# A change to a kernel

A Trainium2 kernel in raw Bass. Each change is traced through the code before it is run; then its result is given, and at the end why.

## The inputs

From the reference program:

~~~python
D_MODEL = 1024
BATCH = 1
SEQ = 256
DEPTH = 2
DEC_BATCH = 8
DEC_SEQ = 8
PAST_LEN = 256
PAGE_SIZE = 128
N_META = 16
N_A_LAYERS = DEPTH // 2
N_B_LAYERS = DEPTH - N_A_LAYERS
RWKV_HEAD = 64
RWKV_HEADS = D_MODEL // RWKV_HEAD
DECAY_LORA = 64
AAA_LORA = 64
GATE_LORA = 128
LNX_EPS = 64e-5
DIFF_HEAD = 64
DIFF_HEADS = D_MODEL // (2 * DIFF_HEAD)
QK_WIDTH = 2 * DIFF_HEADS * DIFF_HEAD
V_WIDTH = DIFF_HEADS * 2 * DIFF_HEAD
Q_BLOCK = 128
SUBLN_EPS = 1e-5
N_EXPERTS = 16
N_GROUPS = 4
EXPERTS_PER_GROUP = N_EXPERTS // N_GROUPS
TOPK_GROUPS = 1
TOP_K = 2
D_EXPERT = 512
LN_EPS = 1e-5
DEEPNORM_ALPHA = (2 * DEPTH) ** 0.25
DEEPNORM_BETA = (8 * DEPTH) ** -0.25
kernel_name = 'yoco_rwkv7_diffattn_grouped_moe_step'
~~~

The reference program's inputs, by name, type and shape:

~~~text
x_prompt: float32 [1, 256, 1024]
x_sample: float32 [8, 8, 1024]
cache_k: float32 [20, 128, 16, 64]
cache_v: float32 [20, 128, 8, 128]
page_table: int32 [8, 2]
state_wkv: float32 [8, 1, 16, 64, 64]
state_shift: float32 [8, 1, 1024]
meta_tokens: float32 [16, 1024]
rwkv_mix: float32 [1, 6, 1024]
rwkv_w_rkv: float32 [1, 3, 1024, 1024]
rwkv_decay_w0: float32 [1, 1024]
rwkv_decay_w1: float32 [1, 1024, 64]
rwkv_decay_w2: float32 [1, 64, 1024]
rwkv_a_w0: float32 [1, 1024]
rwkv_a_w1: float32 [1, 1024, 64]
rwkv_a_w2: float32 [1, 64, 1024]
rwkv_g_w1: float32 [1, 1024, 128]
rwkv_g_w2: float32 [1, 128, 1024]
rwkv_kk_ka: float32 [1, 2, 1024]
rwkv_r_k: float32 [1, 16, 64]
rwkv_lnx: float32 [1, 2, 1024]
rwkv_w_out: float32 [1, 1024, 1024]
w_kv_shared: float32 [1024, 2048]
diff_w_q: float32 [1, 1024, 1024]
diff_lambda: float32 [1, 4, 64]
diff_subln: float32 [1, 128]
diff_w_out: float32 [1, 1024, 1024]
router_w: float32 [1024, 16]
router_b: float32 [16]
moe_w_gate: float32 [2, 16, 1024, 512]
moe_w_up: float32 [2, 16, 1024, 512]
moe_w_down: float32 [2, 16, 512, 1024]
post_ln: float32 [2, 2, 2, 1024]
~~~

## The kernel

This version passes the check below. Parts that the changes do not touch are left out, as marked.

~~~python
from contextlib import ExitStack
import math
import numpy as np
import concourse.bass as bass
from concourse import mybir
ALU = mybir.AluOpType
ACT = mybir.ActivationFunctionType
AX = mybir.AxisListType.X
F32 = mybir.dt.float32
BF = mybir.dt.bfloat16
I32 = mybir.dt.int32
U32 = mybir.dt.uint32
FR = mybir.dt.float32r
P = 128
D = 1024
NC = D // P
N_META, SEQ = 16, 256
TP = N_META + SEQ
SB, SS = 8, 8
TS = SB * SS
T = TP + TS
# ... lines 22 to 26 left out
LEVELS = [3] + [max(w - 1, 1).bit_length() for _, w in ORDER[1:]]
NH = 8
PAGE, NPG = 128, 2
E_, G_, F_ = 16, 4, 512
NF = F_ // P
PAIRS = E_ // 2
SLOTS = 64
CAP = 128
NBLK = 1 + -(-(T - SLOTS) // CAP)
NOV = E_ * (NBLK - 1)
QUAD = 4 * SLOTS
# ... lines 38 to 43 stand in the diff
LI = 0.8 - 0.6 * math.exp(-0.3)
BIG = 1e30
TOK = [(0, 128), (128, 128), (256, T - 256)]
TAIL = TP - 2 * P
UNITS = TAIL // SS + SB
# ... lines 49 to 51 left out
L_RKV, L_WO, L_MOE0, L_KV, L_Q, L_DO, L_MOE1 = 0, 6, 8, 56, 60, 62, 64
CHAINS = {
    "stage_mm": (("xt_mm", 6), ("par_mm", 1), ("lora_mm", 1), ("kks_mm", 1), ("gl_mm", 1), ("kk_mm", 8), ("lz_mm", 16),
                 ("nat_in_mm", 8), ("qs_mm", 2), ("ss_mm", 8), ("wkvs_mm", 8), ("g_mm", 2), ("ma_mm", 4), ("bn_mm", 2),
                 ("va_mm", 1), ("mb_mm", 2), ("bt_mm", 4), ("vb_mm", 1), ("gu_mm", 1), ("gr_mm", 4), ("gv_mm", 3),
# ... lines 57 to 67 stand in the diff
    "l_pe": (("l_mm", NCH), ("p_av", 2 * NH)),
    "u_dve": (("u_ready", NCH), ("p_nb", 2 * NH)),
    "lx_dve": (("lx_ready", NCH), ("p_am", 2 * NH)),
    "sub_act": (("sl_sqa", 4), ("sl_sa", 1), ("sl_sqb", 2), ("sl_s", 1)),
}
SHARED = {stage: (name, sum(k for _, k in chain[:i])) for name, chain in CHAINS.items()
          for i, (stage, _) in enumerate(chain)}
OVER = {
# ... lines 76 to 78 left out
    "sp": (("o_weights", 48),),
}
def after(stage, n):
    return n + (SHARED[stage][1] if stage in SHARED else 0)
# ... lines 83 to 126 left out
def build(nc, I, O, const, at):
    ctx = ExitStack()
    with ctx:
        sems = {}
        def S(name):
            name = SHARED.get(name, (name, 0))[0]
            if name not in sems:
                sems[name] = ctx.enter_context(nc.semaphore(name))
            return sems[name]
        A = ctx.enter_context(nc.sbuf_tensor("arena", [P, ARENA], F32))
        ps = ctx.enter_context(nc.psum_tensor("ps", [P, 8, 512], F32))
# ... lines 138 to 155 left out
        def slot(n):
            o = seventh if slot_no(n) == NSLOT else slot_no(n) * SLOT
            return A[:, o:o + SLOT]
# ... lines 159 to 169 left out
        YT = cut(3 * D)
        xT = chan(YT[:, 0:NC * T])
        YT = YT.rearrange("p (t n) -> p t n", t=3)
        c0 = at["maskp"][0]
        common = cut(c0)
# ... lines 175 to 181 left out
        ident, ones, bones = cst("ident"), cst("ones"), cst("bones")
        eps_ln, eps_lnx = common[:, at["eps"][0]:at["eps"][0] + 1], common[:, at["eps"][0] + 1:at["eps"][0] + 2]
# ... lines 184 to 233 left out
        GB = A[:, base:base + 2 * D].rearrange("p (k n) -> p k n", k=2)
        SG = [nc.alloc_sbuf_tensor_at("sg0", [P, T], FR, offset=arena_at + 4 * (base + 2 * D))[:, :]]
# ... lines 236 to 250 left out
        YY = [[exact(f"yy0_{part}", D)[0][:, :] for part in ("hi", "lo")],
# ... lines 252 to 277 left out
        lsum = [cut(8) for _ in range(5)]
# ... lines 279 to 348 left out
        PW = [[split_at(f"pw{j}_{i}", D, o + 2 * D * i) for i in range(2)]
              for j, o in enumerate((lora_at, base + 5 * NC * T, base + 5 * NC * T + 4 * D))]
        PX = [[split_at(f"px{j}_{i}", half, o + 2 * half * i) for i in range(2)]
# ... lines 352 to 359 left out
        def bank(b, n=512):
            return ps[:, b, 0:n]
        def gather_bank(q, i):
            return (0, 1, 4, 5)[i] if q % 4 == 0 else i % 2
# ... lines 364 to 369 stand in the diff
        def prime(eng, who):
            eng.sem_inc(S("o_" + who), 1)
# ... lines 372 to 379 left out
        def over(stage, n, k):
            for who, stages in OVER.items():
                at_ = 1
                for name, adds in stages:
# ... lines 384 to 386 left out
        def overflow(eng, l, who, block, before, after_all, start=None):
            adds = sum(a for _, a in OVER[who])
            def skip(k, n):
                eng.wait_ge(S("o_" + who), adds * n + 1)
                eng.sem_inc(S("o_" + who), adds * k)
# ... lines 392 to 410 left out
            return x[0:n, t, :].rearrange("t (k p) -> t p k", k=NC)[:, 64 * hf:64 * hf + 64, :]
        def eights(n, t, hf):
# ... lines 413 to 418 stand in the diff
            return [(t, hf) for hf in range(2) for t in range(3)]
        def wide(n, k):
# ... lines 421 to 424 left out
        def wait(eng, sem, value):
            if isinstance(value, int) and value <= 0:
                return
            eng.wait_ge(sem, value)
        @block.sync
        def _(sp):
            prime(sp, "sp")
            def load(n, src):
                sp.dma_start(w_in(n) if src.shape[0] == D else w_down(n),
                             src.rearrange("(k p) n -> p k n", p=P)).then_inc(S(f"w_full{slot_no(n)}"), 16)
            def ld(dst, src, name):
                sp.dma_start(dst, src).then_inc(S(name), 16)
# ... lines 437 to 443 left out
            for i, w in enumerate((1, 0, 2)):
                for j in range(2):
                    if 2 * i + j == 5:
                        sp.wait_ge(S("rkv_mm"), 4)
                    if i == j == 0:
                        sp.dma_start(w_in(L_RKV)[:, :, P:512], first_cols[:, :, P:512]).then_inc(S("w_full0"), 16)
# ... lines 450 to 452 left out
            for h in range(2):
                if h == 0:
                    sp.wait_ge(S("wkvs_mm"), after("wkvs_mm", 8))
                else:
                    sp.wait_ge(S("st_mm"), NCH - 2)
# ... lines 458 to 460 left out
            sp.wait_ge(S("out_wkvs0"), 64)
            sp.wait_ge(S("out_wkvs1"), 64)
            def experts(layer, n0):
                wg, wu, wd = I["moe_w_gate"][layer], I["moe_w_up"][layer], I["moe_w_down"][layer]
                def fetch(n, expert, k, sem, half=slice(0, SLOT)):
                    src = (wg, wu, wd)[k][bass.ds(expert, 1)].rearrange("a (p k) n -> p (a k n)", p=P)
                    sp.dma_start(slot(n)[:, half], src[:, half]).then_inc(sem, 16)
                def more_blocks():
                    sp.wait_ge(S("route_ready"), layer + 1)
                    def before():
                        sp.wait_ge(S("down_mm"), 2 * (PAIRS * (layer + 1) - 1))
                    def block(i, b, n):
                        sp.wait_ge(*over("o_sel", n, 0))
                        for k in range(3):
                            fetch(n0 + 6 * (PAIRS - 1) + 3 + k, i, k, S("o_sp"))
                    def after_all():
                        sp.wait_ge(*over("o_add", NOV * (layer + 1) - 1, 6))
                    overflow(sp, layer, "sp", block, before, after_all)
                def free(i, half):
                    if i == NSLOT:
                        if half == 0:
                            sp.wait_ge(S("tile_mm"), 3 * (layer + 1))
                    elif i > NSLOT:
                        j, k = (i - NSLOT - 1) // 6, (i - NSLOT - 1) % 6 // 2
                        sp.wait_ge(S(("gate_mm", "up_mm", "down_mm")[k]), 2 * (PAIRS * layer + j) + 1 + half)
                    elif half == 0:
                        if layer == 0 and i == 0:
                            sp.wait_ge(S("z_ready"), after("z_ready", 8))
                        if layer == 0 and i in (1, 2):
                            sp.wait_ge(S("pw_lo"), 8)
                        if layer == 0 and i == 3:
                            sp.wait_ge(S("wkvp_mm"), after("wkvp_mm", 1))
                        if layer == 1 and i < 4:
                            sp.wait_ge(S("s_av"), UNITS - SB + max((5, 6, 8, 7)[0 if i < 2 else 2:i + 1]))
                        if layer == 1 and i >= 4:
                            sp.wait_ge(S("pw_lo"), 40)
                for j in range(PAIRS):
                    for k in range(3):
                        if j == PAIRS - 1 and k == 1:
                            more_blocks()
                        for e, half in ((0, 0), (1, 0), (0, 1), (1, 1)) if j == 0 or (j, k) == (PAIRS - 1, 2) else ((0, 0), (0, 1), (1, 0), (1, 1)):
# ... lines 502 to 510 left out
                            fetch(n0 + i, 2 * j + e, k, S(f"w_{('full', 'rest')[half]}{slot_no(n0 + i)}"),
                                  slice(half * (SLOT // 2), (half + 1) * (SLOT // 2)))
            experts(0, L_MOE0)
            wkv = I["w_kv_shared"]
            for j in range(6):
                if j % 2 == 0:
                    sp.wait_ge(S(("gate_mm", "up_mm", "down_mm")[j // 2]), 2 * PAIRS)
# ... lines 518 to 521 left out
            for j in range(2):
                if j == 0:
                    sp.wait_ge(S("out_ktm"), 64)
                else:
                    sp.wait_ge(S("p_sc"), after("p_sc", 2 * NH))
# ... lines 527 to 538 stand in the diff
                pool.dma_start(dst, src).then_inc(S(name), 16)
            cd = I["const"]
            xrow = A[:, base:base + 3 * D].rearrange("p (t n) -> p t n", t=3)
            ld(xrow[0:N_META, 0, :], I["meta_tokens"], "in_rows0")
            ld(xrow[0:16, 2, :], xp_rows[2 * P - N_META:SEQ, :], "in_rows2")
# ... lines 544 to 587 left out
            pool.wait_ge(S("wkvp_ready"), after("wkvp_ready", 1))
# ... lines 589 to 591 left out
            pool.wait_ge(S("sc_mm"), added(0, 2, 6))
            gains(0, 1)
            pool.wait_ge(S("ln_x"), 6)
# ... lines 595 to 661 left out
        def _(pe):
            prime(pe, "pe")
            def mm(out, lhsT, rhs, start=True, stop=True):
                return pe.matmul(out, lhsT, rhs, start=start, stop=stop)
# ... lines 666 to 1000 left out
            def out_proj(place, m0, x0, aside):
                aside(-1)
                for k in range(NC):
# ... lines 1004 to 1007 left out
                    for t, (t0, n) in enumerate(TOK):
# ... lines 1009 to 1014 left out
                        if place == 1 and k == 0 and t == 2:
                            pe.wait_ge(S("z2_ready"), after("z2_ready", 4))
# ... lines 1017 to 1024 left out
            def rows_of(g):
# ... lines 1026 to 1029 left out
                if g >= 4:
                    pe.wait_ge(S("ktm_ready" if g < 12 else "vtm_ready"),
# ... lines 1032 to 1059 left out
            def more_block(n0, n):
# ... lines 1061 to 1089 left out
                for t, (t0, k) in enumerate(TOK):
# ... lines 1091 to 1094 left out
            def scatter(l, s, first=0, end=6):
                g = PAIRS * l + TURNS[s][-1]
                pe.wait_ge(S("sg_ready"), g + 1)
                for i, (t, hf) in list(enumerate(parts(s)))[first:end]:
                    t0, k = TOK[t]
# ... lines 1100 to 1110 stand in the diff
                if j:
                    pe.wait_ge(S("xga_ready"), 2 * q + 2)
                    pe.wait_ge(S("xgb_ready"), 2 * q + 2)
                wait(pe, S("ht_ready"), g)
                for k, name in enumerate(("gate_mm", "up_mm")):
                    if k == 1:
                        wait(pe, S("sg_ready"), g)
                        if j == PAIRS - 1:
                            scatter(l, 3, 0, 3)
# ... lines 1120 to 1158 left out
                wait(pe, S("yh_ready"), 2 * g)
                wait(pe, S("yl_ready"), 2 * g)
# ... lines 1161 to 1182 left out
            def experts(l, n0):
                def turn(t):
                    t0, n = TOK[t]
                    pe.wait_ge(S("ln_m"), 6 * l + t + 1)
# ... lines 1187 to 1208 left out
                if l == 0:
                    pe.wait_ge(S("wkvp_ready"), after("wkvp_ready", 1))
                mm(ps[:, 7, 96:128], ones, sums2).then_inc(S("rt_pe"), 1)
# ... lines 1212 to 1228 left out
                for n, (h, t) in enumerate(FIRST):
                    if h == 0:
                        pe.wait_ge(S("sel_ready"), 12 * l + (0, 2, 1).index(t) + 1)
                        pe.wait_ge(S("xtm_hi"), 3 * l + (0, 2, 1).index(t) + 1)
                    else:
                        pe.wait_ge(S("xtm_lo"), 3 * l + (0, 2, 1).index(t) + 1)
                    for i in range(4):
                        gather(4 * l, i, FIRST[n:n + 1])
                for j in range(PAIRS):
                    if j == PAIRS - 1:
                        def before():
# ... lines 1240 to 1259 stand in the diff
            pe.wait_ge(S("masks_ready"), 1)
            units = [(t, h) for t in range(2) for h in range(NH)]
# ... lines 1262 to 1271 left out
            def turn(u):
# ... lines 1273 to 1276 left out
                else:
                    pe.wait_ge(S("vtm_ready"), after("vtm_ready", 8))
# ... lines 1279 to 1281 left out
            def values(u):
# ... lines 1283 to 1286 left out
                if u < 2:
                    pe.wait_ge(S("vtm_ready"), after("vtm_ready", 8))
# ... lines 1289 to 1306 left out
            def unit_scores(i):
# ... lines 1308 to 1321 left out
                rows = [slice(32 * r, 32 * r + 32) for r in range(4)]
# ... lines 1323 to 1341 left out
            def unit_values(i):
# ... lines 1343 to 1346 left out
                wait(pe, S("s_oev"), i)
                if i == 0:
                    pe.wait_ge(S("p_oev"), NU)
                    pe.wait_ge(S("vtm_ready"), after("vtm_ready", 8))
# ... lines 1351 to 1364 left out
            def head_squares(part):
# ... lines 1366 to 1370 left out
                m.then_inc(S("sl_mm"), 1)
# ... lines 1372 to 1397 left out
            pe.wait_ge(S("sr_ready"), after("sr_ready", 1))
            def scale(c, b):
                q = tiles[c % 4]
                mm(bank(b, T), nconst[q, 64 + P * (c // 4):64 + P * (c // 4) + P], anorm[q, :]).then_inc(S("sr_mm"), 1)
            def scales(k):
# ... lines 1403 to 1405 left out
                elif k < 2:
                    for c in (4 + 2 * k, 5 + 2 * k):
                        pe.wait_ge(S("z2_ready"), after("z2_ready", c if k else c - 3))
# ... lines 1409 to 1414 stand in the diff
            def f(out, in_, func, **k):
                return act.activation(out, in_, func, **k)
            def copy(out, in_):
                return act.copy(out, in_)
            def ld(dst, src, name):
                act.dma_start(dst, src).then_inc(S(name), 16)
# ... lines 1421 to 1424 left out
            ld(common[:, 0:P], cd[:, 0:P], "in_ident")
# ... lines 1426 to 1435 left out
            def rw_hi(n):
# ... lines 1437 to 1443 left out
                f(PWR[n % 2][0][:, :].rearrange("p (k n) -> p k n", k=NC), w_in(b)[:, :, P * (n % 4):P * (n % 4) + P],
                  ACT.Copy).then_inc(S("rw_hi"), 1)
# ... lines 1446 to 1460 left out
            def factors(k, part):
                t0, w = ORDER[k]
                sums = T3[:, :, t0:t0 + w] if k else T3S
                if part == 0:
                    wait(act, S("ops_ready"), k)
# ... lines 1466 to 1471 left out
                    else:
                        wait(act, S("st_ready"), k - 3)
# ... lines 1474 to 1486 left out
            def by_sequence(b):
# ... lines 1488 to 1494 left out
                f(SAVB[b % 2], SAV[0], ACT.Identity, scale=rc("bm")[:, b:b + 1]).then_inc(S("savb_ready"), 1)
# ... lines 1496 to 1537 left out
            def rx_hi(i):
                if i:
                    act.wait_ge(S("rkv_mm"), 8 * i)
                for k in range(NC):
                    act.wait_ge(S("mix_ready"), after("mix_ready", 8 * i + k + 1))
                    f(rx_part(i, 0, k), (T1, T2, T3)[i][:, k, :], ACT.Copy).then_inc(S("rx_hi"), 1)
            rx_hi(0)
            for n in range(24):
# ... lines 1546 to 1558 left out
                if n == 10:
                    act.wait_ge(S("kks_mm"), after("kks_mm", 1))
                    f(knorm, bank(5, T), ACT.Sqrt).then_inc(S("kks_ev"), 1)
# ... lines 1562 to 1569 left out
                if n >= 21 and n < 23:
                    factors(0, n - 21)
            for k in range(NCH):
# ... lines 1573 to 1579 stand in the diff
                  ).then_inc(S("ln_sd"), 1)
            def more_block(l, n):
                act.wait_ge(*over("o_gather", n, 1))
                for c in range(NC):
                    m = f(oXg[:, c, :], ps[:, c // 4, P * (c % 4):P * (c % 4) + P], ACT.Identity,
# ... lines 1585 to 1589 left out
                f(oHT, bank(2), ACT.Copy)
                f(oSG, bank(3, T), ACT.Copy)
                f(gsl, ps[:, 3, 400:401], ACT.Copy).then_inc(S("o_act"), 1)
                act.wait_ge(*over("o_down", n, 1))
                act.wait_ge(*over("o_ht", n, 1))
                f(oYY, ps[:, 4:6, :].rearrange("p b n -> p (b n)"), ACT.Identity, scale=gsl).then_inc(S("o_act"), 1)
            def gathered(q, i):
                act.wait_ge(S("xg_mm"), 4 * q + i + 1)
                for c in (2 * i, 2 * i + 1):
                    m = f(Xg[q % 2][:, c, :], ps[:, gather_bank(q, i), QUAD * (c % 2):QUAD * (c % 2) + QUAD], ACT.Identity,
                          scale=turn_gb[q // 4][0][:, c:c + 1], bias=turn_gb[q // 4][1][:, c:c + 1])
                m.then_inc(S("xga_ready"), 1)
            def pair(l, j):
                g, q = PAIRS * l + j, (PAIRS * l + j) // 2
                act.wait_ge(S("gate_mm"), 2 * g + 2)
                wait(act, S("turn_mm"), g)
                f(HS, bank(2), ACT.Silu).then_inc(S("hs_ready"), 1)
                if j < 2 or j % 2 and j < PAIRS - 2:
# ... lines 1608 to 1610 left out
                act.wait_ge(S("sgt_mm"), g + 1)
                f(SG[ROWS[j]], bank(3, T), ACT.Copy)
# ... lines 1613 to 1618 stand in the diff
                    f(YY[ROWS[j]][0][:, 512 * hf:512 * hf + 512], bank(4 + hf), ACT.Identity, scale=gsl).then_inc(S("yh_ready"), 1)
            def normed_copy(l, t):
                n = TOK[t][1]
                if l == 0 and t == 0:
                    act.wait_ge(S("out_wkvp"), 32)
                if t < 2:
                    act.wait_ge(S("ln_x"), 6 * l + 2)
                    act.wait_ge(S("nt_mm"), 14 * l + 2 * t + 2)
                    f(YT[0:n, t, :], YT[0:n, t, :], ACT.Identity, scale=lsum[4][0:n, t:t + 1], bias=lsum[4][0:n, 4 + t:5 + t])
                    act.drain()
                else:
                    act.wait_ge(S("ln_x"), 6 * l + 3)
                f(XTM[0][t][0:n, :].rearrange("t (k p) -> t p k", k=NC), YT[0:n, t, :].rearrange("t (p k) -> t p k", k=NC),
                  ACT.Copy).then_inc(S("xtm_hi"), 1)
# ... lines 1633 to 1636 left out
            def experts(l, n0):
# ... lines 1638 to 1644 left out
                f(lsum[3][:, 7:8], eps_ln, ACT.Sigmoid)
# ... lines 1646 to 1651 left out
                for j in range(PAIRS):
                    if j == PAIRS - 1:
# ... lines 1654 to 1659 stand in the diff
                    act.wait_ge(S(f"w_full{slot_no(n)}"), landed(n))
                wait(act, S("proj_mm"), co - 1)
                f(PW[1][co % 2][0][:, :].rearrange("p (k n) -> p k n", k=NC),
                  w_in(n)[:, :, P * (co % 4):P * (co % 4) + P], ACT.Copy).then_inc(S("pw_hi"), 1)
            def wide_hi(place, l, n0, k):
# ... lines 1665 to 1671 left out
                wait(act, S("step_mm"), 7 * l + k - 1 if k >= 2 else 0)
                f(PW[2 * place][k % 2][0][:, :].rearrange("p (s n) -> p s n", s=2), wide(n0, k), ACT.Copy).then_inc(S("pw_hi"), 1)
            def px_hi(place, X, c):
                f(x_part(place, 0, c), X[:, c, :], ACT.Copy).then_inc(S("px_hi"), 1)
# ... lines 1676 to 1687 left out
            f(gnorm[:, 0:256], ps[:, 6, 0:256], ACT.Sqrt, scale=1.0 / N, bias=eps_lnx).then_inc(S("sd_a"), 1)
# ... lines 1689 to 1694 left out
            f(gnorm[:, 256:T], ps[:, 6, 256:T], ACT.Sqrt, scale=1.0 / N, bias=eps_lnx).then_inc(S("sd_b"), 1)
            for i in range(3):
                act.wait_ge(S("bt_mm"), after("bt_mm", i + 2))
                copy(rT[:, 3 + i, :], bank((2, 1, 3)[i], T)).then_inc(S("bu_ev"), 1)
            act.wait_ge(S("gu_mm"), after("gu_mm", 1))
            copy(T1[:, 2, :], bank(0, T)).then_inc(S("gu_ev"), 1)
            for c in range(2):
                act.wait_ge(S("gv_mm"), after("gv_mm", c + 1))
                copy(rT[:, 6 + c, :], bank(2 - c, T)).then_inc(S("gv_ev"), 1)
            for c in range(2):
                act.wait_ge(S("z_ready"), after("z_ready", c + 1))
                px_hi(0, T3, c)
                if c == 0:
                    act.wait_ge(S("gv_mm"), after("gv_mm", 3))
                    copy(T1[:, 3, :], bank(3, T)).then_inc(S("gv_ev"), 1)
# ... lines 1710 to 1712 left out
                act.wait_ge(S("z_ready"), after("z_ready", c + 1))
                px_hi(0, T3, c)
# ... lines 1715 to 1721 stand in the diff
                if c % 2 == 0:
                    act.wait_ge(S("nt_mm"), 6 + c + 1)
                    f(aKT[:, c, :], bank(c, T), ACT.Identity, scale=plv[0][1][0][:, c:c + 1], bias=plv[0][1][1][:, c:c + 1])
# ... lines 1725 to 1758 left out
            def weights(u):
# ... lines 1760 to 1763 left out
                for j in range(2):
                    f(PP[u % 3][:, j, 0:P * t + P], ps[:, 2 * (u % 2) + j, 0:P * t + P], ACT.Exp, scale=0.125,
                      bias=st4[u % 2][:, j:j + 1], accum_out=st4[u % 2][:, 2 + j:3 + j]).then_inc(S("p_exp"), 1)
# ... lines 1767 to 1770 left out
            def unit_weights(i):
# ... lines 1772 to 1775 left out
                f(PS[i % 2][:, 0:nk], ps[:, SCB[i], 0:nk], ACT.Exp, scale=0.125, bias=st4[i % 2][:, 0:1],
                  accum_out=st4[i % 2][:, 2:3]).then_inc(S("s_exp"), 1)
# ... lines 1778 to 1787 left out
            for i in range(UNITS):
                b = i + 2 - TAIL // SS
                for hf in range(2):
                    if i + 2 < UNITS:
                        act.wait_ge(S("kt_mm"), 4 * b + hf + 1)
                        wait(act, S("s_sc"), i + 1 if b >= 2 else 0)
# ... lines 1794 to 1803 left out
                if i == UNITS - 1:
                    act.wait_ge(S("sl_mm"), after("sl_mm", 1))
                    f(anorm[:, 0:256], ps[:, 0, 0:256], ACT.Sqrt, scale=1.0 / P, bias=eps_ln).then_inc(S("sl_sa"), 1)
# ... lines 1807 to 1816 left out
            act.wait_ge(S("sl_mm"), after("sl_mm", 2))
            f(anorm[:, 256:T], ps[:, 0, 256:T], ACT.Sqrt, scale=1.0 / P, bias=eps_ln).then_inc(S("sl_s"), 1)
            for c in range(NC):
                act.wait_ge(S("z2_ready"), after("z2_ready", c + 1))
                px_hi(1, aOT, c)
                if c % 2:
                    wide_hi(1, 1, L_DO, (c + 1) // 2)
# ... lines 1824 to 1831 stand in the diff
            tt, tsc, stt, cp = dve.tensor_tensor, dve.tensor_scalar, dve.scalar_tensor_tensor, dve.tensor_copy
            def differences(hf):
                h = slice(4 * hf, 4 * hf + 4)
                if hf:
                    dve.wait_ge(S("diff_ready"), after("diff_ready", 1))
                tsc(sgT[:, h, 0:1], xT[:, h, 0:1], -1.0, None, ALU.mult)
                tt(sgT[:, h, TP:T:SS], ssT.rearrange("p (b c) -> p c b", c=NC)[:, h, :], xT[:, h, TP:T:SS], ALU.subtract)
                dve.drain()
            for i, t in enumerate((1, 0, 2)):
                t0, n = TOK[t]
# ... lines 1842 to 1872 left out
            def scales():
# ... lines 1874 to 1876 left out
                dve.reciprocal(knorm, knorm).then_inc(S("kk_scale"), 1)
            def directions(v):
                for r in range(4):
                    c = 4 * v + r
                    dve.wait_ge(S("kk_mm"), after("kk_mm", c + 1))
                    stt(KK[:, c, :], kT_[:, c, :], kk0[:, c:c + 1], bank(4 + r, T), ALU.mult, ALU.mult).then_inc(S("kk_ready"), 1)
# ... lines 1883 to 1891 left out
            def operands(k, part):
# ... lines 1893 to 1896 left out
                if part == 1:
                    dve.wait_ge(S("ex_ready"), 3 * k + 3)
                    wait(dve, S("o_mm"), k - 2)
# ... lines 1900 to 1903 left out
                if part == 2:
                    wait(dve, S("gh_mm"), 2 * k)
# ... lines 1906 to 2048 left out
            def scaled(c):
# ... lines 2050 to 2054 left out
                stt(sgT[:, c, :], sgT[:, c, :], lnx0[:, c:c + 1], bank(b, T), ALU.mult, ALU.mult).then_inc(S("y_read"), 1)
# ... lines 2056 to 2108 left out
            def total(i, t):
                n = TOK[t][1]
                dve.drain()
                tsc(lsum[1][0:n, t:t + 1], lsum[0][0:n, 2 * t:2 * t + 1], lsum[0][0:n, 2 * t + 1:2 * t + 2], -1.0 / D,
                    ALU.add, ALU.mult).then_inc(S("ln_m"), 1)
            def residual(l, t):
                n = TOK[t][1]
                if l == 0 and t == 0:
                    dve.wait_ge(S("in_rest"), 80)
                dve.wait_ge(S("tile_mm"), 3 * l + t + 1)
                for hf in range(2):
                    h = slice(512 * hf, 512 * hf + 512)
                    stt(YT[0:n, t, h], YT[0:n, t, h], ALPHA, ps[0:n, 2 * t + hf, :], ALU.mult, ALU.add,
                        accum_out=lsum[0][0:n, 2 * t + hf:2 * t + hf + 1])
# ... lines 2123 to 2129 stand in the diff
                n = TOK[t][1]
                deviation(i, t)
                tsc(YT[0:n, t, :], YT[0:n, t, :], lsum[1][0:n, t:t + 1], lsum[4][0:n, t:t + 1], ALU.add, ALU.mult
                    ).then_inc(S("ln_x"), 1)
            def with_gains(t, factor):
                n = TOK[t][1]
                stt(YT[0:n, t, :], YT[0:n, t, :], factor, GB[0:n, 0, :], ALU.mult, ALU.mult)
                dve.drain()
                return stt(YT[0:n, t, :], GB[0:n, 1, :], factor, YT[0:n, t, :], ALU.mult, ALU.add)
            def pick(i):
# ... lines 2140 to 2142 left out
                tsc(rkp, rkp, float(CAP - SLOTS), None, ALU.add)
            def more_block(i, b, n):
# ... lines 2145 to 2151 left out
                for t in range(3):
                    for hf in range(2):
                        k, h = TOK[t][1], slice(512 * hf, 512 * hf + 512)
                        dve.wait_ge(*over("o_scatter", n, 2 * t + hf + 1))
                        tt(YT[0:k, t, h], YT[0:k, t, h], ps[0:k, 6 + hf, :], ALU.add).then_inc(S("o_dve"), 1)
            def four(x, q):
                return x[:, :, 4 * (q % 4):4 * (q % 4) + 4].unsqueeze(3).to_broadcast([P, 3, 4, SLOTS])
            def select(q):
                wait(dve, S("sgt_mm"), 2 * (q - 1))
# ... lines 2161 to 2165 left out
            def gathered(q, i):
                dve.wait_ge(S("xg_mm"), 4 * q + i + 1)
                for c in (2 * i, 2 * i + 1):
                    m = tsc(Xg[q % 2][:, c, :], ps[:, gather_bank(q, i), QUAD * (c % 2):QUAD * (c % 2) + QUAD], turn_gb[q // 4][0][:, c:c + 1],
                            turn_gb[q // 4][1][:, c:c + 1], ALU.mult, ALU.add)
                m.then_inc(S("xgb_ready"), 1)
            def adds(l, s, first=0, end=6):
# ... lines 2173 to 2185 stand in the diff
                    select(q + 1)
                if j == PAIRS - 1:
                    adds(l, 3, 0, 3)
# ... lines 2189 to 2192 left out
                if j == PAIRS - 1:
                    adds(l, 3, 3, 6)
                elif j % 2 == 0 and j:
                    adds(l, j // 2 - 1)
                if j < PAIRS - 2:
                    gathered(q + 1, 2 * (j % 2) + 1)
                for hf in range(2):
                    h = slice(512 * hf, 512 * hf + 512)
                    dve.wait_ge(S("yh_ready"), 2 * g + hf + 1)
                    stt(YY[ROWS[j]][1][:, h], bank(4 + hf), gsl, YY[ROWS[j]][0][:, h].bitcast(F32), ALU.mult, ALU.subtract).then_inc(S("yl_ready"), 1)
            def experts(l, n0):
# ... lines 2204 to 2210 left out
                def remainder(t):
                    n = TOK[t][1]
                    dve.wait_ge(S("xtm_hi"), 3 * l + (0, 2, 1).index(t) + 1)
                    lo, hi = [XTM[h][t][0:n, :].rearrange("t (k p) -> t p k", k=NC) for h in (1, 0)]
                    tt(lo, YT[0:n, t, :].rearrange("t (p k) -> t p k", k=NC), hi.bitcast(F32), ALU.subtract).then_inc(S("xtm_lo"), 1)
# ... lines 2216 to 2246 left out
                dve.wait_ge(S("ln_sd"), 6 * l + 2)
# ... lines 2248 to 2251 left out
                dve.drain().then_inc(S("ln_x"), 2)
# ... lines 2253 to 2260 left out
                tsc(YT[0:n, 2, :], YT[0:n, 2, :], lsum[1][0:n, 2:3], lsum[4][0:n, 2:3], ALU.add, ALU.mult).then_inc(S("ln_x"), 1)
# ... lines 2262 to 2268 left out
                score, sel, a1, a2, r4, g4, msk, _ = rt
# ... lines 2270 to 2326 left out
                dve.wait_ge(S("in_rest"), 80 + 16 * (2 * l + 1))
                for t in range(3):
                    m = with_gains(t, ALPHA)
                m.then_inc(S("yt_ready"), 1)
                for j in range(PAIRS):
# ... lines 2332 to 2340 stand in the diff
                if c % 2:
                    dve.wait_ge(S("nt_mm"), 6 + c + 1)
                    tsc(aKT[:, c, :], bank(c, T), plv[0][1][0][:, c:c + 1], plv[0][1][1][:, c:c + 1], ALU.mult, ALU.add
# ... lines 2344 to 2353 left out
            for co in range(1, 24):
                pw_lo(co)
                if co == 2:
                    dve.wait_ge(S("in_rest"), 80 + 32)
# ... lines 2358 to 2390 left out
            def unit_max(i):
# ... lines 2392 to 2395 left out
                tsc(st[:, 0:1], st[:, 0:1], -0.125, None, ALU.mult).then_inc(S("s_nb"), 1)
            for u in range(NU + 2):
                if u < NU:
# ... lines 2399 to 2404 left out
                    tsc(st[:, 0:2], st[:, 0:2], -0.125, None, ALU.mult).then_inc(S("p_nb"), 1)
# ... lines 2406 to 2423 left out
            for i in range(UNITS):
# ... lines 2425 to 2431 left out
                tsc(w, w, st[:, 4:5], lams[:, 5:6], ALU.mult, ALU.mult).then_inc(S("s_am"), 1)
# ... lines 2433 to 2438 left out
                wait(dve, S("s_av"), i - 1)
# ... lines 2440 to 2453 left out
            dve.drain().then_inc(S("sr_ready"), 1)
            def scaled_out(c):
                dve.wait_ge(S("sr_mm"), after("sr_mm", c + 1))
                b = (6, 7, 4, 5)[c] if c < 4 else 6 + c % 2
                stt(aOT[:, c, :], aOT[:, c, :], subv, bank(b, T), ALU.mult, ALU.mult).then_inc(S("z2_ready"), 1)
# ... lines 2459 to 2473 left out
                wide_lo(1, 32, L_DO, c // 2 + 1)
            for k in range(5, NC):
# ... lines 2476 to 2490 stand in the diff
        "diff_w_q", "diff_lambda", "diff_subln", "diff_w_out", "router_w", "router_b", "moe_w_gate", "moe_w_up",
        "moe_w_down", "post_ln"]
_OUTS = [("y_prompt", (1, SEQ, D)), ("y_sample", (SB, SS, D)), ("new_k_prompt", (1, TP, 2 * NH, N)),
# ... lines 2494 to 2502 left out
    arrays, I, O = {"in_const": const}, {}, {}
# ... lines 2504 to 2512 left out
~~~

## The check

Each version is built for the chip and then run in the instruction-level simulator with its race detector on. The run must end, and the outputs must be finite and agree with the reference within bounds. A version can fail by a data race, a semaphore race, a deadlock, NaN or inf, wrong values, a read of memory that it has not written, or a refusal by the build. The simulator fills memory that was never written with NaN and refuses most reads of bytes that still belong to an earlier tile. The race detector takes semaphore waits and drains, with what follows from them, as order. Queue order serves between TensorE's matmuls and transposes, except in the row-tile case below; on another engine it does not order a compute instruction's write after an earlier compute instruction's read, whatever the distance. It also counts as data races, when nothing orders them, two engines on one PSUM bank and 32-partition quadrant, reads included; two matmuls from different row tiles of one tiling mode into one bank and quadrant; and two Pool instructions in which different Q7 cores both read or both write the same 16 partitions, the cores being counted from each operand's start partition. A wait on an engine's compute instruction covers its earlier compute instructions. Most reads of SBUF or PSUM bytes last written under another tensor's name are refused, padding included.

## Change 1, to the kernel above

~~~diff
--- before.py
+++ after.py
@@ -38,6 +38,8 @@
 TURNS = [(0, 1), (2, 3), (4, 5), (6,), (7,)]
 PARTS = [(0, 0), (0, 1), (0, 2), (1, 0), (1, 2), (1, 1)]
 FIRST = [(0, 0), (0, 2), (0, 1), (1, 0), (1, 2), (1, 1)]
+ENDS = (0, 2, 1)
+LAST = [(0, 0), (1, 0), (2, 0), (0, 1), (2, 1), (1, 1)]
 ROWS = [0, 1, 0, 1, 0, 1, 0, 0]
 ALPHA = 4.0 ** 0.25
 KAPPA = math.exp(-0.5)
@@ -57,11 +59,11 @@
                  ("gx_mm", 8), ("wkvp_mm", 1)),
     "stage_act": (("xt_half", 3), ("lora_ev", 1), ("kks_ev", 1), ("gl_ev", 1), ("lz_ev", 16), ("nat_ev", 8), ("qs_ready", 2),
                   ("savb_ready", 8), ("wkvs_ready", 8), ("gate_ev", 2), ("sq_a", 4), ("sd_a", 1), ("sq_b", 2), ("bt_ev", 1), ("sd_b", 1),
-                  ("bu_ev", 3), ("gu_ev", 1), ("gv_ev", 3), ("wkvp_ready", 1)),
+                  ("bu_ev", 3), ("gu_ev", 1), ("gv_ev", 3), ("wkvp_ready", 1), ("last_add", 2), ("y_last", 2)),
     "stage_dve": (("mix_ready", 48), ("kk_scale", 1), ("kk_ready", 8), ("past_ready", 1), ("os_ready", 1), ("sts_ready", 8), ("rkr_ready", 1),
                   ("gn_a", 4), ("bn_ev", 2), ("gn_b", 2), ("gr_ready", 1), ("z_ready", 8)),
-    "kv_mm": (("ktr_mm", 8), ("vtr_mm", 8), ("sl_mm", 2), ("sr_mm", 8)),
-    "kv_dve": (("ktm_ready", 8), ("vtm_ready", 8), ("sr_ready", 1), ("z2_ready", 8)),
+    "kv_mm": (("ktr_mm", 8), ("vtr_mm", 8), ("sl_mm", 2), ("sr_mm", 8), ("row_mm", 2)),
+    "kv_dve": (("ktm_ready", 8), ("vtm_ready", 8), ("sr_ready", 1), ("z2_ready", 8), ("last_rows", 1)),
     "stage_pool": (("diff_ready", 1), ("q_zero", 1)),
     "mv_pe": (("mv_mm", NCH), ("p_sc", 2 * NH)),
     "u_pe": (("u_mm", NCH), ("p_tr", 2 * NH)),
@@ -364,6 +366,8 @@
         def heads(v):
             return v
         pw = [(0, 112), (112, 112), (224, 32)]
+        centred = slot(L_MOE1 + 6 * (PAIRS - 1))[:, 0:3 * D].rearrange("p (t n) -> p t n", t=3)
+        spread = slot(L_MOE1 + 6 * (PAIRS - 1))[:, 3 * D:3 * D + T - 256]
         block = ctx.enter_context(nc.Block())
         xp_rows = I["x_prompt"][0]
         xs_rows = I["x_sample"].rearrange("b s d -> (b s) d")
@@ -413,6 +417,10 @@
             return ps[0:n, 2 * t + hf, :].rearrange("t (p k) -> t p k", k=NC)
         def added(l, s, k):
             return 6 * (len(TURNS) * l + s) + k
+        def summed(l, s, k):
+            return added(l, s, k) - l
+        def last_bank(t, hf):
+            return ((6, 7, 0), (1, 3, 2))[hf][t]
         def parts(s):
             if s < len(TURNS) - 1:
                 return [(t, hf) for t in range(3) for hf in range(2)]
@@ -527,12 +535,16 @@
                 load(L_DO + j, I["diff_w_out"][0][:, 512 * j:512 * j + 512])
             experts(1, L_MOE1)
             yp = O["y_prompt"][0]
-            for t, rows in enumerate(((N_META, P, yp[0:P - N_META, :]), (0, P, yp[P - N_META:2 * P - N_META, :]),
-                                      (0, TAIL, yp[2 * P - N_META:SEQ, :]))):
-                sp.wait_ge(S("y_rows"), t + 1)
-                ld(rows[2], YT[rows[0]:rows[1], t, :], "out_y")
+            sp.wait_ge(S("y_rows"), 1)
+            ld(yp[0:P - N_META, :], YT[N_META:P, 0, :], "out_y")
+            for hf in range(2):
+                h = slice(512 * hf, 512 * hf + 512)
+                sp.wait_ge(S("y_rows"), 2 + hf)
+                ld(yp[P - N_META:2 * P - N_META, h], YT[:, 1, h], "out_y")
+            sp.wait_ge(S("y_last"), after("y_last", 2))
+            ld(yp[2 * P - N_META:SEQ, :], YT[0:TAIL, 2, :], "out_y")
             ld(O["y_sample"].rearrange("b s d -> (b s) d"), YT[TAIL:TAIL + TS, 2, :], "out_y")
-            sp.wait_ge(S("out_y"), 16 * 4)
+            sp.wait_ge(S("out_y"), 16 * 5)
         @block.gpsimd
         def _(pool):
             def ld(dst, src, name):
@@ -1100,11 +1112,27 @@
                     ready = 2 * g + 2 if s < len(TURNS) - 1 else 2 * g + 1 + hf
                     pe.wait_ge(S("yh_ready"), ready)
                     pe.wait_ge(S("yl_ready"), ready)
-                    wait(pe, S("add_done"), added(l, s, i - 1) if s or i > 1 else 0)
+                    wait(pe, S("add_done"), summed(l, s, i - 1) if s or i > 1 else 0)
                     for j in TURNS[s]:
                         for h in range(2):
                             m = mm(ps[0:k, 6 + i % 2, :], SG[ROWS[j]][:, t0:t0 + k], YY[ROWS[j]][h][:, 512 * hf:512 * hf + 512],
                                    j == TURNS[s][0] and h == 0, j == TURNS[s][-1] and h == 1)
+                    m.then_inc(S("sc_mm"), 1)
+            def last_scatter(l):
+                s = len(TURNS) - 1
+                j = TURNS[s][-1]
+                g = PAIRS * l + j
+                pe.wait_ge(S("sg_ready"), g + 1)
+                pe.wait_ge(S("add_done"), summed(l, s - 1, 6))
+                for t, hf in LAST:
+                    t0, k = TOK[t]
+                    b = last_bank(t, hf)
+                    for h, name in enumerate(("yh_ready", "yl_ready")):
+                        pe.wait_ge(S(name), 2 * g + 1 + hf)
+                        if (t, hf, h) == (2, 1, 0):
+                            mm(ps[0:k, b, :], ident[0:k, 0:k], YT[0:k, 2, 512:1024], True, False)
+                        m = mm(ps[0:k, b, :], SG[ROWS[j]][:, t0:t0 + k], YY[ROWS[j]][h][:, 512 * hf:512 * hf + 512],
+                               h == 0 and (t, hf) != (2, 1), h == 1)
                     m.then_inc(S("sc_mm"), 1)
             def pair(l, n0, j):
                 g, q, o = PAIRS * l + j, (PAIRS * l + j) // 2, 2 * SLOTS * (j % 2)
@@ -1240,20 +1268,21 @@
                             pe.wait_ge(S("yh_ready"), 2 * (PAIRS * l + j))
                             pe.wait_ge(S("yl_ready"), 2 * (PAIRS * l + j))
                             pe.wait_ge(S("sg_ready"), PAIRS * l + j)
-                            pe.wait_ge(S("add_done"), added(l, 2, 6))
+                            pe.wait_ge(S("add_done"), summed(l, 2, 6))
                         def after_all():
                             pe.wait_ge(*over("o_y", NOV * (l + 1) - 1, 1))
                             pe.wait_ge(*over("o_add", NOV * (l + 1) - 1, 6))
                         overflow(pe, l, "pe", lambda i, b, n: more_block(n0, n), before, after_all)
                     pair(l, n0, j)
-                scatter(l, len(TURNS) - 1)
+                last_scatter(l)
             out_proj(0, 0, 0, norm_and_gate)
             experts(0, L_MOE0)
-            for t, (t0, n) in enumerate(TOK):
-                pe.wait_ge(S("ln_x"), 3 + t + 1)
+            for i, t in enumerate(ENDS):
+                t0, n = TOK[t]
+                pe.wait_ge(S("ln_x"), 3 + i + 1)
                 for c in range(NC):
                     m = pe.transpose(ps[:, c, t0:t0 + n], YT[0:n, t, P * c:P * c + P], ident[0:n, 0:n])
-                    if t == 2:
+                    if i == 2:
                         m.then_inc(S("nt_mm"), 1)
             key_value_query()
             pe.wait_ge(S("kvq_ev"), 24)
@@ -1409,6 +1438,16 @@
                         scale(c, 6 + c % 2)
             out_proj(1, 32, 16, scales)
             experts(1, L_MOE1)
+            n = TOK[2][1]
+            pe.wait_ge(S("in_rest"), 80 + 64)
+            for hf in range(2):
+                mm(ps[0:n, 4 + hf, :], ones[0:1, 0:n], GB[0:1, 1, 512 * hf:512 * hf + 512], True, False)
+            for _ in range(4):
+                mm(ps[:, 0, 0:384], ident, common[:, 0:384])
+            pe.wait_ge(S("last_rows"), after("last_rows", 1))
+            for hf in range(2):
+                mm(ps[0:n, 4 + hf, :], spread[0:n, :], centred[0:n, 2, 512 * hf:512 * hf + 512], False, True
+                   ).then_inc(S("row_mm"), 1)
         @block.scalar
         def _(act):
             prime(act, "act")
@@ -1573,7 +1612,7 @@
                 chunk(k)
             def spread_of(i, t):
                 n = TOK[t][1]
-                act.wait_ge(S("ln_m"), 3 * i + t + 1)
+                act.wait_ge(S("ln_m"), 3 * i + (ENDS.index(t) if i % 2 else t) + 1)
                 f(SQ[0:n], YT[0:n, t, :], ACT.Square, bias=lsum[1][0:n, t:t + 1], accum_out=lsum[2][0:n, t:t + 1])
                 act.drain()
                 f(lsum[3][0:n, t:t + 1], lsum[2][0:n, t:t + 1], ACT.Sqrt, scale=1.0 / D, bias=eps_ln[0:n]
@@ -1613,6 +1652,8 @@
                 copy(gsl, ps[:, 3, 400:401]).then_inc(S("sg_ready"), 1)
                 if j % 2 == 0 and 0 < j < PAIRS - 2:
                     gathered(q + 1, 0)
+                if j == PAIRS - 1:
+                    f(lsum[3][:, 7:8], eps_ln, ACT.Sqrt)
                 act.wait_ge(S("sg_ready"), g + 1)
                 for hf in range(2):
                     act.wait_ge(S("down_mm"), 2 * g + 2 if j < PAIRS - 1 else 2 * g + 1 + hf)
@@ -1654,6 +1695,9 @@
                         act.wait_ge(S("route_ready"), l + 1)
                         overflow(act, l, "act", lambda i, b, n: more_block(l, n), lambda: None, lambda: None)
                     pair(l, j)
+                n = TOK[2][1]
+                act.wait_ge(S("sc_mm"), added(l, len(TURNS) - 1, LAST.index((2, 1)) + 1))
+                f(YT[0:n, 2, 512:1024], ps[0:n, last_bank(2, 1), :], ACT.Identity, accum_out=lsum[0][0:n, 5:6]).then_inc(S("last_add"), 1)
             def pw_hi(co):
                 n = L_KV + co // 4
                 if co % 4 == 0:
@@ -1715,7 +1759,7 @@
             act.wait_ge(S("wkvp_mm"), after("wkvp_mm", 1))
             copy(QW.rearrange("p c n -> p (c n)"), ps[0:64, 6:8, :].rearrange("p b n -> p (b n)")).then_inc(S("wkvp_ready"), 1)
             experts(0, L_MOE0)
-            for t in range(3):
+            for t in ENDS:
                 spread_of(1, t)
             pw_hi(0)
             for c in range(NC):
@@ -1824,8 +1868,12 @@
             for k in range(5, NC):
                 wide_hi(1, 1, L_DO, k)
             experts(1, L_MOE1)
-            for t in range(3):
+            for t in ENDS:
                 spread_of(3, t)
+            n = TOK[2][1]
+            for hf in range(2):
+                act.wait_ge(S("row_mm"), after("row_mm", hf + 1))
+                f(YT[0:n, 2, 512 * hf:512 * hf + 512], ps[0:n, 4 + hf, :], ACT.Copy).then_inc(S("y_last"), 1)
         @block.vector
         def _(dve):
             prime(dve, "dve")
@@ -2123,7 +2171,7 @@
                 total(2 * l, t)
             def deviation(i, t):
                 n = TOK[t][1]
-                dve.wait_ge(S("ln_sd"), 3 * i + t + 1)
+                dve.wait_ge(S("ln_sd"), 3 * i + (ENDS.index(t) if i % 2 else t) + 1)
                 dve.reciprocal(lsum[4][0:n, t:t + 1], lsum[3][0:n, t:t + 1])
                 dve.drain()
             def normalize(i, t):
@@ -2173,13 +2221,22 @@
                 for i, (t, hf) in list(enumerate(parts(s)))[first:end]:
                     n, h = TOK[t][1], slice(512 * hf, 512 * hf + 512)
                     dve.wait_ge(S("sc_mm"), added(l, s, i + 1))
-                    if s < len(TURNS) - 1:
-                        tt(YT[0:n, t, h], YT[0:n, t, h], ps[0:n, 6 + i % 2, :], ALU.add).then_inc(S("add_done"), 1)
-                    else:
-                        stt(YT[0:n, t, h], YT[0:n, t, h], 1.0, ps[0:n, 6 + i % 2, :], ALU.mult, ALU.add,
-                            accum_out=lsum[0][0:n, 2 * t + hf:2 * t + hf + 1]).then_inc(S("add_done"), 1)
-                        if hf:
-                            total(2 * l + 1, t)
+                    tt(YT[0:n, t, h], YT[0:n, t, h], ps[0:n, 6 + i % 2, :], ALU.add).then_inc(S("add_done"), 1)
+            def last_add(l, t, hf):
+                n, h = TOK[t][1], slice(512 * hf, 512 * hf + 512)
+                dve.wait_ge(S("sc_mm"), added(l, len(TURNS) - 1, LAST.index((t, hf)) + 1))
+                stt(YT[0:n, t, h], YT[0:n, t, h], 1.0, ps[0:n, last_bank(t, hf), :], ALU.mult, ALU.add,
+                    accum_out=lsum[0][0:n, 2 * t + hf:2 * t + hf + 1]).then_inc(S("add_done"), 1)
+            def last_adds(l):
+                last_add(l, 0, 0)
+                last_add(l, 0, 1)
+                total(2 * l + 1, 0)
+                last_add(l, 1, 0)
+                last_add(l, 2, 0)
+                last_add(l, 1, 1)
+                dve.wait_ge(S("last_add"), after("last_add", l + 1))
+                total(2 * l + 1, 2)
+                total(2 * l + 1, 1)
             def pair(l, j):
                 g, q = PAIRS * l + j, (PAIRS * l + j) // 2
                 if j % 2 == 0 and j < PAIRS - 2:
@@ -2332,9 +2389,9 @@
                     if j == PAIRS - 1:
                         overflow(dve, l, "dve", more_block, lambda: None, lambda: None, pick)
                     pair(l, j)
-                adds(l, len(TURNS) - 1)
+                last_adds(l)
             experts(0, L_MOE0)
-            for t in range(3):
+            for t in ENDS:
                 normalize(1, t)
             pw_lo(0)
             for c in range(NC):
@@ -2476,15 +2533,24 @@
                 wide_lo(1, 32, L_DO, k)
             experts(1, L_MOE1)
             dve.wait_ge(S("in_rest"), 80 + 64)
-            centred = slot(L_MOE1 + 6 * (PAIRS - 1))[:, 0:3 * D].rearrange("p (t n) -> p t n", t=3)
             dve.drain()
-            for t in range(3):
+            def centre(t):
                 n = TOK[t][1]
                 stt(centred[0:n, t, :], YT[0:n, t, :], lsum[1][0:n, t:t + 1], GB[0:n, 0, :], ALU.add, ALU.mult)
-            for t in range(3):
-                n = TOK[t][1]
-                deviation(3, t)
-                stt(YT[0:n, t, :], centred[0:n, t, :], lsum[4][0:n, t:t + 1], GB[0:n, 1, :], ALU.mult, ALU.add).then_inc(S("y_rows"), 1)
+            centre(2)
+            centre(0)
+            n = TOK[2][1]
+            dve.wait_ge(S("ln_sd"), 9 + 2)
+            dve.reciprocal(lsum[4][0:n, 2:3], lsum[3][0:n, 2:3])
+            dve.drain()
+            tsc(spread[0:n, :], ident[0:n, 0:n], lsum[4][0:n, 2:3], None, ALU.mult).then_inc(S("last_rows"), 1)
+            centre(1)
+            deviation(3, 0)
+            stt(YT[:, 0, :], centred[:, 0, :], lsum[4][:, 0:1], GB[:, 1, :], ALU.mult, ALU.add).then_inc(S("y_rows"), 1)
+            deviation(3, 1)
+            for hf in range(2):
+                h = slice(512 * hf, 512 * hf + 512)
+                stt(YT[:, 1, h], centred[:, 1, h], lsum[4][:, 1:2], GB[:, 1, h], ALU.mult, ALU.add).then_inc(S("y_rows"), 1)
 _INS = ["x_prompt", "x_sample", "cache_k", "cache_v", "page_table", "state_wkv", "state_shift", "meta_tokens",
         "rwkv_mix", "rwkv_w_rkv", "rwkv_decay_w0", "rwkv_decay_w1", "rwkv_decay_w2", "rwkv_a_w0", "rwkv_a_w1",
         "rwkv_a_w2", "rwkv_g_w1", "rwkv_g_w2", "rwkv_kk_ka", "rwkv_r_k", "rwkv_lnx", "rwkv_w_out", "w_kv_shared",
~~~

### Trace

**Step 1, the diff in order.**
- Constants: `ENDS = (0, 2, 1)` and `LAST`, the order of the last turn.
- `CHAINS`: `last_add` 2 and `y_last` 2 end `stage_act`; `row_mm` 2 ends `kv_mm`; `last_rows` 1 ends `kv_dve`.
- `centred` moves up; `spread` takes columns 3072 to 3151 of the same slot.
- `summed` is `added - l`; `last_bank` gives banks 6, 7, 0 for half 0 and 1, 3, 2 for half 1.
- Sync: five output DMAs, waits on `y_rows` and `y_last`.
- PE: `scatter` waits on `summed`; `last_scatter` uses six banks; transposes run in `ENDS` order; a tail writes banks 4 and 5, plus four matmuls into bank 0.
- ACT: `spread_of` index, an early `Sqrt`, a `last_add` read of bank 2, and final copies from banks 4 and 5.
- DVE: `adds` simplified, `last_add`/`last_adds` new, `deviation` index, new final normalisation.

**Step 2, does `add_done` still count right?** Turns 0 to 3 give 24. The last turn gives `last_add` five times on DVE: (0,0), (0,1), (1,0), (2,0), (1,1). That is 29 per layer. `summed(1, 0, 1)` = 31 - 1 = 30 = 29 + 1, which is what `scatter` needs for i = 2 of layer 1. `summed(0, 3, 6)` = 24, and `summed(1, 3, 6)` = 54 - 1 = 53 = 29 + 24. Both agree. `sc_mm` still receives six per turn, so its waits keep `added`.

**Step 3, do the chained semaphores stay in order?** On ACT, `wkvp_ready` comes before `experts(0)`, then `last_add` for l = 0, then l = 1, then two `y_last`. All are ACT increments in program order. `row_mm` follows the eight `sr_mm` of `out_proj(1)`, all on PE. `last_rows` follows the eight `z2_ready` on DVE. No wait can be met by a foreign increment here.

**Step 4, can `last_scatter` write its banks safely?** PE waits `sg_ready` g+1 and `summed(l, s - 1, 6)`, so the DVE reads of banks 6 and 7 are over. ACT increments `sg_ready` after reading banks 2 and 3, and its `HS` read is earlier on that queue. A wait on it covers both. The gather banks 0 and 1 were consumed before the last pair's gate and up work. Lines that assign the up output's bank are left out; the down projection needs `ht_ready`, which is produced after that output is read. `yh_ready` and `yl_ready` at 2g+1+hf cover each half of `YY`. Within the six writes each bank is used once, so DVE and ACT readers do not meet PE inside this function.

**Step 5, the identity seed for (2,1).** `ident[0:k, 0:k]` with k = 80 and `YT[0:k, 2, 512:1024]` gives an 80 by 512 output, one bank. It starts with True, and the first `YY` matmul has start False because `(t, hf) != (2, 1)` is false. The flags agree with the PSUM page of the Trainium skill: the first write clears and the rest add. `YT` was finished by turn 3, covered by the same `add_done` wait. ACT writes this half of `YT` only after `sc_mm` reaches item 5, so PE's read is over. Its accumulator column 5 is read by DVE's `total` after `last_add`. That chain holds.

**Step 6, statistics order.** `last_adds` calls `total` for t = 0, 2, 1, matching `ENDS`. For i = 3, `spread_of` waits `ln_m` at 10, 11 and 12, and `ln_sd` rises to the same values. DVE waits 11 for t = 2, 10 for t = 0 and 12 for t = 1. In layer 0 `ln_x` goes to 4, 5, 6 in the same order; PE waits 3 + i + 1. The transposes touch all eight banks, but `ln_x` at 4 follows all of `last_adds`, including the wait for ACT's bank 2 read. `nt_mm` fires at i = 2, when all three column ranges are present.

**Step 7, the PE tail, line by line.** After `last_scatter(1)` PE issues:
`pe.wait_ge(S("in_rest"), 80 + 64)`
then two K = 1 matmuls into banks 4 and 5. The last readers of banks 4 and 5 were the `yh` and `yl` instructions, and `last_scatter` already waited both to 2g + 2. Those are closed.

Next comes `mm(ps[:, 0, 0:384], ident, common[:, 0:384])`, four times. Who still uses bank 0? `last_bank(2, 0)` is `(6, 7, 0)[2]` = 0. The third scatter puts the sum for (2,0) there, and DVE reads it in `last_add(l, 2, 0)` through `ps[0:n, last_bank(t, hf), :]`, waiting only `sc_mm` at item 3.

**Step 8, is that read ordered before the overwrite?** DVE's sequence is (0,0), then (0,1), which needs `sc_mm` item 4, then `total(.., 0)` with a drain, then (1,0), then (2,0). PE meanwhile finishes items 5 and 6. Its later waits are `yh_ready`/`yl_ready` at 2g + 2, met before these DVE adds, and `in_rest`. The last `add_done` value PE waits for is `summed(1, 3, 6)` = 53; the increment from (2,0) is 53 + 4 = 57, and PE never waits for it. `last_rows` would cover it, but that wait stands after the four matmuls.

Could `in_rest` carry the order? It is incremented by DMAs that fetch `GB`. The Pool lines that guard the last fetch are left out. The printed one for layer 0 waits on `sc_mm`, a PE count. No printed line makes the fetch depend on the last DVE adds.

So the write to partitions 0 to 127, columns 0 to 383 of bank 0 is unordered with DVE's read of partitions 0 to 79 of the same bank. PE could also destroy the sum before DVE takes it. The PSUM page says a TensorE write and a VectorE read in one bank and quadrant at once raise a collision, and that the chip does not arbitrate.

**Step 9, the remaining places.** `spread` ends at column 3152, within a slot of 4096. `centred` t = 2 and `spread` are both written before `last_rows`, and PE waits for it. ACT's overwrite of `YT` t = 2 follows `row_mm`, which follows DVE's centre and ACT's own square through `ln_sd`. The output DMAs number 1 + 2 + 1 + 1 = 5, matching `16 * 5`. `y_rows` gives 1, then 2 and 3. No cycle of waits appears.

**Step 10, weighing.** Counts, order of statistics and output all close. The warm-up matmuls into bank 0 do not: DVE's read in `last_add(1, 2, 0)` has no ordering against them. The forecast is a race report on PSUM bank 0 between TensorE and VectorE; wrong values would be only a later consequence. The one reservation is the unseen guard on the last `GB` fetch.

Verdict before the run: it fails with a data race (chance of passing: 8 in 100).

### Result

The version failed with a data race.

~~~text
PsumBankConflict: PSUM bank conflict (core 0): DVE READ(ps) and the earlier PE WRITE(ps) both use PSUM bank 0, partitions 0-31, and nothing orders them: the earlier instruction is PE instruction #6563 and engine DVE is only synchronized with PE instructions through #6552.
Prior Instruction I-9613 :  PE Matmult out=[dt.float32@ps_set:[[4096, 128], [1, 384]]] in=[dt.float32@arena_set+27648:[[53168, 128], [1, 384]], dt.float32@arena_set+27648:[[53168, 128], [1, 128]]] start_tensor_calc=True stop_tensor_calc=True tile_size=(128, 128) tile_position=(0, 0) 
Current Instruction I-13261 : DVE TensorScalarPtr wait:S[sc_mm]>=57 out=[dt.float32@arena_set+26624:[[53168, 80], [1, 512]], dt.float32@arena_set+51508:[[53168, 80], [1, 1]]] in=[dt.float32@arena_set+26624:[[53168, 80], [1, 512]], 1, dt.float32@ps_set:[[4096, 80], [1, 512]]] op0=AluOpType.mult reverse0=False op1=AluOpType.add reverse1=False apply_transpose=False is_tensor_scalar_addr=False is_scalar_tensor_tensor=True is_tensor_tensor_scan=False negate_second_output=False  update:S[add_done]++1
~~~

## Trying a fix

Steps 7 and 8 found this fault. PE #6563 is the bank 0 warm-up; DVE I-13261, waiting only for `sc_mm` >= 57, reads (2,0) there and raises `add_done` to 57. PE needs that wait; no other bank is free of readers or sums.

~~~diff
--- before.py
+++ after.py
@@ -1443,4 +1443,5 @@
             for hf in range(2):
                 mm(ps[0:n, 4 + hf, :], ones[0:1, 0:n], GB[0:1, 1, 512 * hf:512 * hf + 512], True, False)
+            pe.wait_ge(S("add_done"), summed(1, len(TURNS) - 1, 4))
             for _ in range(4):
                 mm(ps[:, 0, 0:384], ident, common[:, 0:384])
~~~

`summed(1, 4, 4)` is 6 * 9 + 4 - 1 = 57, raised by the DVE add of (2,0), the fourth of that turn. All four matmuls then follow the read of bank 0. The fifth add's increment follows the counted ones on DVE, so it cannot race. Those adds need only scatters already issued, so no cycle forms. Hidden faults in the new tail, such as its numerics, remain the main risk, and a small one. Chance of passing: 88 in 100.

The patched version passed the check.

The run confirms that the wait for 57 orders DVE's read of bank 0 before the filler and opens no deadlock; the version was not run on a chip. It is a cure. The filler no longer overlaps DVE's first four last-turn adds. "PE needs that wait; no other bank is free of readers or sums" is false: before the bias matmuls, banks 4 and 5 are free, so the loop could move there, which this run did not test.

## Why change 1 failed

The deciding rule is in the check's text and on the PSUM page of the Trainium skill: two engines on one bank and quadrant need order. Before the change the last turn used only banks 6 and 7, and PE issued nothing after `experts(1, L_MOE1)`.

A chip could be harmed: the matmuls can overwrite the sum before DVE takes it, or collide with the read, which the PSUM page says is not arbitrated (not run).

The trace in hindsight. The trace reached the real cause, and steps 7 and 8 decided it. Step 4 rested on left-out lines for the up output's bank; the last pair's gather waits, on `xga_ready` and `xgb_ready` at `2 * q + 2`, are printed and bear it out for banks 0 and 1. Step 8 left the guard on the last `GB` fetch open; the message settles that it gives no order, since DVE's read is unordered with the PE write. The patched version, with the same scatter banks and `add_done` increments, supports steps 2 to 6 and 9 for the simulator. The trace named no second fault.

To carry over. When a matmul is added, find the other engines' reads and writes of its target bank in the quadrants it writes, and find what orders each of them against it; a read of a sum that the matmul would overwrite has to come first. If it has the start flag and shares a bank and quadrant with an accumulation, check also that it does not come between that group's first and last matmul.
